# A change to a kernel

A Trainium2 kernel in raw Bass. Each change is traced through the code before it is run; then its result is given, and at the end why.

## The inputs

From the reference program:

~~~python
D_MODEL = 1024
BATCH = 1
SEQ = 512
DEPTH = 2
N_MIXERS = 2
HEAD_DIM = 64
V_DIM = 2 * HEAD_DIM
N_HEADS = D_MODEL // V_DIM
QK_WIDTH = N_HEADS * 2 * HEAD_DIM
V_WIDTH = N_HEADS * V_DIM
ROT_DIM = HEAD_DIM // 4
ROPE_THETA = 500000.0
Q_BLOCK = 128
CONV_WIDTH = 3
CONV_DIM = D_MODEL
D_FF = 4 * D_MODEL
EPS = 1e-6
N_ATTN = (DEPTH + 1) // 2
N_CONV = DEPTH // 2
N_A_LAYERS = DEPTH // 2
N_B_LAYERS = DEPTH - N_A_LAYERS
DN_ALPHA = (2 * DEPTH) ** 0.25
DN_BETA = (8 * DEPTH) ** -0.25
SSD_EXPAND = 2
SSD_D_INNER = SSD_EXPAND * D_MODEL
SSD_HEAD_DIM = 64
SSD_N_HEADS = SSD_D_INNER // SSD_HEAD_DIM
SSD_N_GROUPS = 8
SSD_HEADS_PER_GROUP = SSD_N_HEADS // SSD_N_GROUPS
SSD_D_STATE = 128
SSD_CONV = 4
SSD_CHUNK = 128
SSD_GN = SSD_N_GROUPS * SSD_D_STATE
SSD_CONV_DIM = SSD_D_INNER + 2 * SSD_GN
SSD_IN_DIM = 2 * SSD_D_INNER + 2 * SSD_GN + SSD_N_HEADS
SSD_DT_MIN = 0.001
SSD_DT_MAX = 0.1
MLA_N_HEADS = D_MODEL // 128
MLA_Q_RANK = 384
MLA_KV_RANK = 256
MLA_NOPE = 128
def setup_inputs(seed=0):
    out = dict(first_inputs(seed))
    for name, value in second_inputs(seed + 1).items():
        if name != "x":
            out[name + "_2"] = value
    return out
def setup_inputs(seed=0):
    import zlib
    import numpy as np
    out = dict(_drawn_inputs(seed))
    spreads = {}
    factors = {'attn_lambda_q2': 8.0,
     'norm_mlp_post': 3.092,
     'ssd_conv_b_2': 8.0,
     'ssd_D_2': 8.0,
     'ssd_norm_g_2': 8.0,
     'kv_norm_g_2': 8.0,
     'kv_up_k_2': 3.083,
     'q_down_proj_2': 2.676,
     'q_norm_g_2': 8.0,
     'q_up_proj_2': 2.731,
     'ffn_conv_b_2': 6.678}
    for name, (base, spread) in spreads.items():
        noise = np.random.default_rng([zlib.crc32(name.encode()), seed]).standard_normal(out[name].shape)
        drawn = base * np.exp(spread * noise) if base else spread * noise
        out[name] = __import__('jax').numpy.asarray(drawn.astype(out[name].dtype))
    for name, factor in factors.items():
        out[name] = (out[name] * factor).astype(out[name].dtype)
    return out
~~~

## The kernel

This version passes the check below. Parts that the changes do not touch are left out, as marked.

~~~python
import math
from contextlib import ExitStack, contextmanager
import numpy as np
import concourse.bass as bass
from concourse import mybir
F32 = mybir.dt.float32
F32R = mybir.dt.float32r
I32 = mybir.dt.int32
ACT = mybir.ActivationFunctionType
ALU = mybir.AluOpType
AX_X = mybir.AxisListType.X
P = 128
T = 512
TB = T // P
D = 1024
DT_ = D // P
HEADS = 8
NEG = -float(2 ** 100)
SEED = 8
# ... lines 20 to 23 left out
HALF_ROT = 8
# ... lines 25 to 72 left out
        self.slot, self.k, self.width, self.source, self.use, self.freed = slot, k, width, source, use, freed
# ... lines 74 to 76 left out
def program(nc, a, out, sections=SECTIONS):
    ctx = ExitStack()
    V, NV = vector_columns()
    C, NC = constant_columns()
    def sb(name, shape, dt=F32):
        return ctx.enter_context(nc.sbuf_tensor(name, shape, dt))
    xT = sb("xT", [P, DT_, T])
    acc = sb("acc", [P, DT_, T])
    stg_offset = -(-nc.sbuf_base // 32) * 32
    stg = sb("stg", [P, RING, SLAB])
    wl = nc.alloc_sbuf_tensor_at("wl", [P, RING, SLAB], F32R, offset=stg_offset)
    wh = sb("wh", [P, RING, SLAB], F32R)
    hh = sb("hh", [P, DT_, T], F32R)
    hl = sb("hl", [P, DT_, T], F32R)
    bf_offset = -(-nc.sbuf_base // 32) * 32 + 10 * 4 * T
    bh = sb("bh", [P, 16, T], F32R)
    bf = nc.alloc_sbuf_tensor_at("bf", [P, 5, T], F32, offset=bf_offset)
    bl = sb("bl", [P, 16, T], F32R)
    vec = sb("vec", [P, NV])
    con = sb("con", [P, C["mask"]])
    cr = sb("cr", [P, P + P + SSD_H], F32R)
# ... lines 98 to 104 stand in the diff
    ps = ctx.enter_context(nc.psum_tensor("ps", [P, 8, T], F32))
    ident, ones = con[:, C["ident"]:C["ident"] + P], con[:, C["ones"]:C["ones"] + P]
    rot2 = con[:, C["rot2"]:C["rot2"] + P]
# ... lines 108 to 120 left out
    class s:
# ... lines 122 to 146 left out
        stat_in = new("stat_in")
        stat_used = new("stat_used")
# ... lines 149 to 241 left out
        kvq_hi = new("kvq_hi")
        kvq_lo = new("kvq_lo")
# ... lines 244 to 294 left out
    for section in sections:
# ... lines 296 to 321 left out
        elif section == "mla":
# ... lines 323 to 345 left out
            st_mo = square_stage("latent attention out", a["attn_out_proj_2"][0], DT_, 4, (8,))
# ... lines 347 to 377 left out
    def load_slabs(sp, first, end, behind=None):
        for n, slab in enumerate(slabs[first:end], first):
# ... lines 380 to 383 left out
            to = stg[:, slab.slot, 0:slab.k * slab.width].rearrange("p (k c) -> p k c", k=slab.k)
            width = slab.width // len(slab.source)
            for m, source in enumerate(slab.source):
                sp.dma_start(to[:, :, m * width:(m + 1) * width], source).then_inc(s.landed[slab.slot], 16)
# ... lines 388 to 422 left out
    def multiply(pe, st, pos, i, po, xh, xl, x0, col0=0, m=P, first=True, last=True, signal=True, ready=None,
                 j0=0):
# ... lines 425 to 435 left out
    def multiply_together(pe, st, parts, i, h):
        for pos, _ in parts:
            pe.wait_ge(s.lo_done, st.at(pos, i) + 1)
        for j in range(DT_):
            h.ready(pe, j)
            for pos, po in parts:
# ... lines 442 to 453 left out
    class Dense:
        def __init__(self, st, xh, xl, parts, ready, kind, gather=None, from_parts=False, tail=0):
            self.gather, self.from_parts, self.tail = gather, from_parts, tail
            self.shift = gather == "sums"
            self.st, self.xh, self.xl, self.parts, self.ready, self.kind = st, xh, xl, parts, ready, kind
            self.tiles = len(st.slabs) // parts
            self.ring = 4 if tail else min(self.tiles, 4)
            self.bank = 4 if parts > 1 or (self.tiles > 4 and not tail) else 0
            self.full = DT_ - tail
            self.before = acc_before[0]
            acc_before[0] += self.full
            if self.shift:
                self.f0, self.sh0 = next_tally("gathered"), tally("shifted", DT_)
                self.v0 = {x: tally(x, 3) for x in ("cross_stat", "cross_var", "cross_bc")}
                self.sum_bank = 3 if parts > 1 else 7
            self.g0 = tally("sq_sum", self.full + 1 + 2 * tail) if gather else 0
# ... lines 470 to 476 stand in the diff
            if j0 == 0:
                pe.wait_ge(s.lo_done, self.st.at(n, 0) + 1)
            slab = slabs[self.st.at(n, 0)]
            for j in range(j0, end):
                w = slice(j * P, (j + 1) * P)
# ... lines 482 to 491 stand in the diff
            if not self.early:
                return n - self.ring + 1
            return max([m + 1 for m in range(n) if self.banks[m] == self.banks[n]], default=0)
        def together(self, pe):
            for n in range(self.early):
                pe.wait_ge(s.lo_done, self.st.at(n, 0) + 1)
            for j in range(DT_):
                self.ready(pe, j)
                for n in range(self.early):
                    slab = slabs[self.st.at(n, 0)]
                    w = slice(j * P, (j + 1) * P)
                    end = product(pe, ps[:, self.banks[n], :], wh[:, slab.slot, w], wl[:, slab.slot, w],
                                  self.xh[:, j, :], self.xl[:, j, :], j == 0, j == DT_ - 1)
                    if j == DT_ - 1:
                        end.then_inc(s.multiplied, 1)
                yield j
        def tensor(self, pe):
            st = self.st
            for n, i, t in self.order()[self.early:]:
                if n not in self.rows:
                    pe.wait_ge(s.acc_done, SEED + self.before + self.bank_user(n))
                x0 = 0
                for q in range(self.parts):
                    pos = t * self.parts + q
# ... lines 516 to 531 stand in the diff
            st = self.st
            if self.shift:
                return self.shifted_scalar(act)
            for n, i, t in self.order():
                hi_after(act, st, (t + 1) * self.parts - 1, i)
                if self.gather == "squares":
                    act.wait_ge(s.acc_done, n + (SEED + self.before + 1))
                    act.wait_ge(s.sq_sum, n + (SEED + self.g0))
                    act.activation(tmp[:, 4 + n % 2, :], tile(acc, n), ACT.Square).then_inc(s.acc_sq, 1)
        def shift_sum(self, pe):
            pe.wait_ge(s.gathered, self.f0 + 1)
            for b in range(TB):
                end = pe.matmul(ps[:, self.sum_bank, b:b + 1], gather[:, b * P:(b + 1) * P], ones[:, 0:1],
                                start=b == 0, stop=True, skip_group_check=True)
            end.then_inc(s.cross_stat, 1)
        def shift_spread(self, pe):
            pe.wait_ge(s.cross_var, self.v0["cross_var"] + 1)
            for b in range(TB):
# ... lines 550 to 552 left out
        def shift_mean(self, dve):
            dve.wait_ge(s.cross_stat, self.v0["cross_stat"] + 1)
            dve.tensor_scalar(half_mean, ps[:, self.sum_bank, 0:4], 1.0 / (2 * P), None, ALU.mult)\
# ... lines 556 to 562 stand in the diff
                end = dve.scalar_tensor_tensor(acc[:, n, :], xT[:, n, :], DN_ALPHA, shift, ALU.mult, ALU.subtract)
            else:
                end = dve.tensor_tensor(acc[:, n, :], acc[:, n, :], shift, ALU.subtract)
            end.then_inc(s.shifted, 1)
# ... lines 567 to 582 stand in the diff
        def shifted_sum(self, dve, n):
            k = self.square_order().index(n)
            dve.wait_ge(s.acc_sq, self.sq0 + k + 1)
            dve.wait_ge(s.sq_sum, SEED + self.g0 + k + 1)
            dve.tensor_tensor(gather2, gather2, self.square_place(k), ALU.add).then_inc(s.sq_sum, 1)
        def shifted_out(self, dve, n):
            wait_product(dve, self.st, (n % self.tiles + 1) * self.parts - 1, n // self.tiles)
# ... lines 590 to 592 left out
        def shifted_vector(self, dve):
            dve.memset(gather2, LN_EPS * D / P).then_inc(s.sq_sum, 1)
            self.shifted_out(dve, 0)
# ... lines 596 to 602 stand in the diff
            for n in (0, 1, 3):
                self.shift_tile(dve, n)
            for n, done in ((4, 2), (5, 0), (6, 1)):
# ... lines 606 to 608 left out
            for n in range(3, self.full):
# ... lines 610 to 625 left out
        def shifted_scalar(self, act):
            for n, i, t in self.order():
                hi_after(act, self.st, (t + 1) * self.parts - 1, i)
# ... lines 629 to 633 left out
        def shifted_gpsimd(self, pool):
            def low(n):
                lo_after(pool, self.st, (n % self.tiles + 1) * self.parts - 1, n // self.tiles)
            def more(k, n):
# ... lines 638 to 664 left out
        def vector(self, dve):
# ... lines 666 to 670 left out
            for j, i, t in self.order():
                wait_product(dve, st, (t + 1) * self.parts - 1, i)
# ... lines 673 to 681 left out
                if self.gather:
                    dve.wait_ge(s.acc_sq, j + (self.sq0 + 1))
                    src = tmp[:, 4 + j % 2, :]
                    dve.wait_ge(s.sq_sum, j + (SEED + self.g0 + 1))
                    dve.tensor_tensor(gather, gather, src, ALU.add).then_inc(s.sq_sum, 1)
# ... lines 687 to 694 left out
    class Up:
# ... lines 696 to 711 left out
        ahead, more = 4, 2
# ... lines 713 to 727 left out
        def vector(self, dve):
            for i in loop(dve, self.st.iters):
                for t in range(4):
# ... lines 731 to 734 left out
                    dve.tensor_tensor(tile(bl, 4 * i + t), tmp[:, 2 + t % 2, :],
# ... lines 736 to 749 left out
    class Reduction:
        count = 0
        stats = 0
        pows = 0
        def __init__(self, n, width, eps, bank, bank_in=7, squares=None):
            self.bank_in = bank_in
            self.n, self.scale, self.eps, self.bank = n, 1.0 / width, eps, bank
            self.r, self.s0, self.p = Reduction.count, Reduction.stats, Reduction.pows
            self.q0 = Reduction.sq
            Reduction.count += 1
            Reduction.stats += n
# ... lines 761 to 769 stand in the diff
            for b in range(TB):
                end = pe.matmul(ps[:, 7, b:b + 1], src[:, b * P:(b + 1) * P], ones[:, 0:1],
                                start=j == 0 and b == 0, stop=j == self.n - 1, skip_group_check=True)
            end.then_inc(s.stat_used, 1)
        def variance(self, dve):
            dve.wait_ge(s.stat_used, SEED + self.s0 + self.n)
# ... lines 776 to 780 left out
        def ready(self, eng):
            eng.wait_ge(s.bc_done, self.r + 1)
    class Deferred:
        def __init__(self, gain, layer):
# ... lines 785 to 787 left out
            self.s0 = tally("pre_stat", 1)
            self.f = tally("factor", 2)
        def square(self, act, j):
            if j > 1:
                act.wait_ge(s.pre_sum, self.a0 + j - 1)
            act.activation(tmp[:, 4 + j % 2, :], xT[:, j, :], ACT.Square).then_inc(s.pre_sq, 1)
# ... lines 794 to 800 left out
        def stat(self, pe):
            pe.wait_ge(s.pre_sum, self.a0 + DT_)
            for b in range(TB):
                end = pe.matmul(ps[:, 7, b:b + 1], gather[:, b * P:(b + 1) * P], ones[:, 0:1],
                                start=b == 0, stop=True, skip_group_check=True)
            end.then_inc(s.pre_stat, 1)
        def vector(self, dve):
            dve.wait_ge(s.pre_stat, self.s0 + 1)
# ... lines 809 to 813 left out
        def ready(self, pe, k):
            pe.wait_ge(s.h_lo, self.h + k + 1)
    class DeferredSpread:
# ... lines 817 to 820 left out
        def ready(self, pe, k):
            pe.wait_ge(s.h_lo, self.h + k + 1)
    class Plain:
# ... lines 824 to 826 left out
        def ready(self, pe, k):
            pe.wait_ge(s.h_lo, self.h + k + 1)
    class PreNorm:
# ... lines 830 to 837 left out
        def scalar(self, act):
# ... lines 839 to 845 left out
            for j in range(DT_):
                act.wait_ge(s.sq_sum, SEED + self.g0 + j)
                act.activation(tmp[:, 4 + j % 2, :], xT[:, j, :], ACT.Square).then_inc(s.acc_sq, 1)
# ... lines 849 to 860 left out
        def stat(self, pe):
            pe.wait_ge(s.const_r, 2)
            pe.wait_ge(s.sq_sum, SEED + self.g0 + DT_ + 1)
            for b in range(TB):
                end = pe.matmul(ps[:, self.BANK, b:b + 1], gather[:, b * P:(b + 1) * P], ones[:, 0:1], start=b == 0,
                                stop=True, skip_group_check=True)
            end.then_inc(s.cross_stat, 1)
# ... lines 868 to 886 left out
        def ready(self, pe, k):
            pe.wait_ge(s.h_lo, self.h + k + 1)
    class Crossing:
        STAT, SPREAD = (5, 9)
        def __init__(self, gain, layer, dense, then):
# ... lines 892 to 902 left out
            n = 2 * d.tail
            self.m0, self.e0 = tally("tail_mm", d.tail), tally("tail_acc", n)
            self.q0, self.a0 = d.sq0 + d.full, SEED + d.g0 + d.full + 1
            self.r0 = tally("cross_rstd", 2)
            self.x = tally("x", 2 * DT_)
        def number(self, half, n):
            return half * len(self.tail) + n - self.tail[0]
        def tail_products(self, pe, half):
            d = self.dense
            st, cols = d.st, half_columns(half)
            for n in self.tail:
# ... lines 914 to 916 left out
                x0 = 0
                for q in range(d.parts):
                    pos = t * d.parts + q
                    slab = slabs[st.at(pos, i)]
                    pe.wait_ge(s.lo_done, st.at(pos, i) + 1)
                    for j in range(slab.k):
                        w = slice(j * slab.width, (j + 1) * slab.width)
                        end = product(pe, po, wh[:, slab.slot, w], wl[:, slab.slot, w], d.xh[:, x0 + j, cols],
                                      d.xl[:, x0 + j, cols], x0 + j == 0, q == d.parts - 1 and j == slab.k - 1)
                        if j == slab.k - 1:
                            if half == 1:
                                end.then_inc(s.multiplied, 1)
                            elif q == d.parts - 1:
                                end.then_inc(s.tail_mm, 1)
                        yield
                    x0 += slab.k
        def bank_free(self, pe, half, n):
# ... lines 934 to 940 stand in the diff
        def head_products(self, pe, half):
            parts = self.next.head(pe)
            cols = half_columns(half)
            if half == 0:
                for k, _ in parts:
                    pe.wait_ge(s.lo_done, k + 1)
            first = self.next.first if half == 1 else len(parts)
            for some in (parts[:first], parts[first:]):
                for j in range(DT_ if some else 0):
# ... lines 950 to 957 left out
                    if some[0] is parts[0]:
                        yield j
                    elif j == 2:
                        self.next.turn_in(pe)
        def tensor(self, pe):
            for _ in self.tail_products(pe, 0):
                pass
            for n, _ in enumerate(self.tail_products(pe, 1)):
                if n == self.STAT:
                    self.stat(pe, 0)
                if n == self.SPREAD:
                    self.spread(pe, 0)
            pe.wait_ge(s.acc_done, SEED + self.dense.before + self.dense.full)
            if not self.next:
                self.stat(pe, 1)
# ... lines 973 to 980 left out
        def tail_square(self, act, half, n):
            bank, cols, k = self.bank[half, n], half_columns(half), self.number(half, n)
            act.wait_ge(s.tail_acc, self.e0 + k + 1)
            act.activation(ps[:, bank, cols], acc[:, n, cols], ACT.Square).then_inc(s.acc_sq, 1)
# ... lines 985 to 1000 left out
        def ahead(self):
            return self.next.ahead if self.next else 0
        def tail_out(self, dve, half, n):
# ... lines 1004 to 1006 left out
            else:
                wait_product(dve, d.st, (n % d.tiles + 1) * d.parts - 1, n // d.tiles)
            cols = half_columns(half)
            d.evict(dve, n, ps[:, self.bank[half, n], cols], cols).then_inc(s.tail_acc, 1)
        def tail_sum(self, dve, half, n):
            k, cols = self.number(half, n), half_columns(half)
            dve.wait_ge(s.acc_sq, self.q0 + k + 1)
# ... lines 1014 to 1066 left out
        def done(self, eng, j, half=1):
            eng.wait_ge(s.x_new, self.x + half * DT_ + j + 1)
    class SquareCrossing(Crossing):
        squares = gather
        def __init__(self, gain, layer, dense, then, factor=None):
# ... lines 1072 to 1075 left out
        def stat(self, pe, half):
            bank = self.bank[half, DT_ - 1]
            pe.wait_ge(s.sq_sum, self.a0 + self.number(half, DT_ - 1) + 1)
            for b in (2 * half, 2 * half + 1):
                end = pe.matmul(ps[:, bank, half * T // 2 + b:half * T // 2 + b + 1], gather[:, b * P:(b + 1) * P],
                                ones[:, 0:1], start=b == 2 * half, stop=True, skip_group_check=True)
            end.then_inc(s.cross_stat, 1)
# ... lines 1083 to 1099 left out
        def variance(self, dve, half):
            dve.wait_ge(s.cross_stat, self.s1 + half + 1)
            b = slice(2 * half, 2 * half + 2)
            sums = ps[:, self.bank[half, DT_ - 1], half * T // 2 + 2 * half:half * T // 2 + 2 * half + 2]
            if self.factor:
                self.factor.wait_factor(dve)
                dve.scalar_tensor_tensor(stat4[:, b], sums, 1.0 / D, r_four[:, b], ALU.mult,
                                         ALU.add).then_inc(s.cross_var, 1)
            else:
                dve.tensor_scalar(stat4[:, b], sums, 1.0 / D, EPS, ALU.mult, ALU.add).then_inc(s.cross_var, 1)
# ... lines 1110 to 1121 left out
    class LayerCrossing(Crossing):
        squares = gather2
        def __init__(self, gain, bias, layer, dense, last=False):
            super().__init__(gain, layer, dense, None if last else Plain())
            self.bias = bias
# ... lines 1127 to 1133 stand in the diff
        def bank_free(self, pe, half, n):
            super().bank_free(pe, half, n)
            if self.dense.parts == 1 and (half, n) == (1, DT_ - 1):
                pe.wait_ge(s.shifted, self.dense.sh0 + DT_)
        def stat(self, pe, half):
            bank, n0 = self.bank[half, DT_ - 1], half * T // 2
            pe.wait_ge(s.gathered, self.f1)
            pe.wait_ge(s.sq_sum, self.a0 + self.number(half, DT_ - 1) + 1)
            parts = [(gather, 0)] + [(acc[:, n, :], 0) for n in range(self.dense.summed(), DT_)] + [(gather2, 2)]
            for k, (src, to) in enumerate(parts):
                for b in range(2):
                    c = n0 + b * P
                    end = pe.matmul(ps[:, bank, n0 + to + b:n0 + to + b + 1], src[:, c:c + P], ones[:, 0:1],
                                    start=k == 0 and b == 0, stop=k > len(parts) - 3, skip_group_check=True)
            end.then_inc(s.cross_stat, 1)
        def spread(self, pe, half):
            bank = self.bank[half, DT_ - 1]
            pe.wait_ge(s.ln_small, self.l0 + 3 * half + 3)
            for src, at in ((rstd4, half), (shift_scaled, 1 - half)):
                for b in range(2):
                    c = 2 * half + b
                    end = pe.transpose(ps[:, bank, at * T // 2 + b * P:at * T // 2 + (b + 1) * P],
                                       src[:, c:c + 1].to_broadcast([P, P]), ident)
# ... lines 1157 to 1159 left out
        def high(self, act, half, j):
# ... lines 1161 to 1163 left out
            if self.next:
# ... lines 1165 to 1212 left out
    class DiffAttention:
        V_, Q_, K_, A_ = 8, 9, 10, 11
# ... lines 1215 to 1220 left out
        def score_products(self, pe, h, b, components=(0, 1)):
            for q, k in ((bh, bh), (bh, bl), (bl, bh)):
                for c in components:
                    bank, off = score_place(h, c, b)
                    rows = slice(64 * c, 64 * c + 64)
                    pe.matmul(ps[:, bank, off:off + (b + 1) * P], q[rows, self.Q_, b * P:(b + 1) * P],
                              k[rows, self.K_, 0:(b + 1) * P], start=q is bh and k is bh, stop=False,
                              skip_group_check=True)
        def score_masks(self, pe, h, blocks):
            for c, b in blocks:
                bank, off = score_place(h, c, b)
                pe.matmul(ps[:, bank, off + b * P:off + (b + 1) * P], ident_r, mask_r, start=False, stop=True,
                          skip_group_check=True).then_inc(s.scores_done, 1)
# ... lines 1234 to 1264 left out
        def rotate(self, sp, h, c):
# ... lines 1266 to 1270 left out
            for base in (0, 64):
                for half in range(2):
                    to, src = (slice(base + x * HALF_ROT, base + (x + 1) * HALF_ROT) for x in (half, 1 - half))
                    sp.dma_start(tmp[to, 3 + c, :], tmp[src, c, :]).then_inc(s.rotated[c], 16)
# ... lines 1275 to 1279 left out
        def out_transposed(self, pe, h, v_head):
            pe.wait_ge(s.v_lo, TB * v_head + TB)
# ... lines 1282 to 1285 left out
        def tensor(self, pe):
            for c in range(3):
                multiply(pe, self.st, c, 0, ps[:, 5 + c, :], hh, hl, 0,
                         ready=(lambda j: self.h.ready(pe, j), None,
# ... lines 1290 to 1294 left out
            def body(h, before):
# ... lines 1296 to 1304 left out
                else:
                    pe.wait_ge(s.v_lo, TB)
# ... lines 1307 to 1331 left out
        def raw(self, act, h, c, more=True):
# ... lines 1333 to 1440 left out
        def v_low(self, dve, h):
            dve.wait_ge(s.v_hi, TB * h + TB)
# ... lines 1443 to 1484 left out
        def ready(self, pe, k):
            pe.wait_ge(s.ot_lo, SEED + k + 1)
    class ShortConv:
# ... lines 1488 to 1505 left out
        ahead, more = 4, 2
# ... lines 1507 to 1509 left out
        def scalar(self, act):
            for j in range(DT_):
                act.wait_ge(s.stat_used, SEED + self.h.red.s0 + j - 1)
                act.activation(ps[:, 6 + j % 2, :], xT[:, j, :], ACT.Square).then_inc(s.stat_in, 1)
            for i in loop(act, 4):
                for u in range(2):
                    if i == 0 and u == 0:
                        self.h.red.ready(act)
                        act.activation(self.r, ps[:, 7, :], ACT.Copy).then_inc(s.conv_factor, 1)
                        act.activation(self.r_squared, ps[:, 7, :], ACT.Square).then_inc(s.conv_factor, 1)
# ... lines 1520 to 1526 left out
        def norm_squares(self, dve):
            red = self.h.red
            for j in range(DT_):
                dve.wait_ge(s.stat_in, red.q0 + j + 1)
                if j:
                    dve.wait_ge(s.stat_used, SEED + red.s0 + j)
                    dve.tensor_tensor(gather, gather, ps[:, 6 + j % 2, :], ALU.add).then_inc(s.stat_used, 1)
                else:
                    dve.tensor_copy(gather, ps[:, 6, :]).then_inc(s.stat_used, 1)
        def norm_sum(self, pe):
            pe.wait_ge(s.stat_used, SEED + self.h.red.s0 + DT_)
            for b in range(TB):
                end = pe.matmul(ps[:, 5, b:b + 1], gather[:, b * P:(b + 1) * P], ones[:, 0:1], start=b == 0, stop=True,
                                skip_group_check=True)
            end.then_inc(s.stat_used, 1)
# ... lines 1542 to 1576 left out
    class GatedUp:
# ... lines 1578 to 1584 left out
        ahead, more = 4, 2
# ... lines 1586 to 1631 left out
    class Latents:
        cos, sin = acc[:, 6, :], acc[:, 7, :]
        KV = 6
        Q_BANK = (3, 1, 2)
        scale = (MLA_NOPE + MLA_ROPE) ** -0.5
        q_scale = oss
        def __init__(self, st, h):
            self.st, self.h = st, h
            self.kv = Reduction(2, KV_RANK, EPS, 6)
# ... lines 1641 to 1643 left out
        def tensor(self, pe):
            def rows(j):
                if j == 5:
                    for n in range(2):
                        self.kv.stat(pe, n)
            pe.wait_ge(s.kvq_copied, 2)
            multiply(pe, self.st, 4, 0, ps[:, 1, :], hh, hl, 0, ready=rows)
# ... lines 1651 to 1664 left out
        def spread(self, pe):
            pe.wait_ge(s.cross_rstd, self.v0["cross_rstd"] + 1)
            for b in range(TB):
                end = pe.transpose(ps[:, 6, b * P:(b + 1) * P], rstd4[:, b:b + 1].to_broadcast([P, P]), ident)
# ... lines 1669 to 1676 stand in the diff
            return [(self.st.at(pos, 0), ps[:, pos, :]) for pos in range(4)]
        def q_high(self, act, j):
            act.activation(hh[:, j, :], ps[:, self.Q_BANK[j], :], ACT.Copy, scale=v("q_g", j)).then_inc(s.kvq_hi, 1)
        def scalar(self, act):
# ... lines 1681 to 1687 stand in the diff
            act.wait_ge(s.ang_done, 16)
            act.activation(self.cos, tmp[:, 3, :], ACT.Sin).then_inc(s.tab_done, 1)
# ... lines 1690 to 1696 stand in the diff
            for j in range(2):
                act.wait_ge(s.kvq_norm, j + 1)
                act.activation(bh[:, self.KV + j, :], acc[:, j, :], ACT.Copy).then_inc(s.kvq_hi, 1)
            wait_product(act, self.st, 5, 0)
            self.q_high(act, 2)
            act.wait_ge(s.kr_done, 3)
# ... lines 1703 to 1709 stand in the diff
                act.activation(hl[other, 5 + e, :], acc[other, 2, :], ACT.Copy, scale=0.0).then_inc(s.kr_zero, 1)
        def q_low(self, dve, n, j):
            dve.wait_ge(s.kvq_hi, n)
            dve.scalar_tensor_tensor(hl[:, j, :], ps[:, self.Q_BANK[j], :], v("q_g", j), hh[:, j, :].bitcast(F32),
                                     ALU.mult, ALU.subtract).then_inc(s.kvq_lo, 1)
        def vector(self, dve):
# ... lines 1716 to 1738 left out
            dve.wait_ge(s.stat_used, SEED + self.kv.s0 + 2)
# ... lines 1740 to 1749 left out
            for j in range(2):
                dve.wait_ge(s.kvq_hi, 3 + j)
                dve.tensor_tensor(bl[:, self.KV + j, :], acc[:, j, :], bh[:, self.KV + j, :].bitcast(F32),
                                  ALU.subtract).then_inc(s.kvq_lo, 1)
# ... lines 1754 to 1758 left out
            for e in range(2):
                rows = slice(64 * e, 64 * e + 64)
                dve.wait_ge(s.kvq_hi, 6 + e)
                dve.tensor_tensor(hl[rows, 5 + e, :], acc[rows, 2, :], hh[rows, 5 + e, :].bitcast(F32),
                                  ALU.subtract).then_inc(s.kvq_lo, 1)
        def query_variance(self, dve):
            dve.wait_ge(s.stat_used, SEED + self.q.s0 + 3)
# ... lines 1766 to 1769 left out
            dve.wait_ge(s.m_scale, 1)
        def gpsimd(self, pool):
            split.lo(pool, self.st.end)
# ... lines 1773 to 1778 stand in the diff
        QN, QR, KN, A_ = 8, 9, 10, 12
        V_ = (11, 15)
        WHERE = {3: (0, 0), 2: (1, 0), 0: (1, 384), 1: (2, 0)}
# ... lines 1782 to 1785 left out
        def __init__(self, st, lat):
            self.st, self.lat = st, lat
# ... lines 1788 to 1801 left out
        def project_key(self, pe, h):
            multiply(pe, *self.weights("key", h), ps[:, 6, :], bh, bl, Latents.KV)
# ... lines 1804 to 1822 left out
        def scores(self, pe, h):
            pe.wait_ge(s.m_lo, 2 * h + 2)
            pe.wait_ge(s.m_r_lo, h // 2 + 1)
            for b in (3, 2, 0, 1):
# ... lines 1827 to 1829 left out
                product(pe, po, bh[:, self.QN, q], bl[:, self.QN, q], bh[:, self.KN, 0:n], bl[:, self.KN, 0:n],
# ... lines 1831 to 1833 left out
                product(pe, po, bh[:, self.QR, q], bl[:, self.QR, q], hh[:, kr, 0:n], hl[:, kr, 0:n],
# ... lines 1835 to 1838 left out
        def values(self, pe, h):
            pe.wait_ge(s.m_v_lo, 4 * (h // 2) + 4)
            pe.wait_ge(s.m_out_lo, h + SEED)
            for kt in range(TB):
                t, off = TRI[kt]
                w, k = slice(off, off + (TB - kt) * P), slice(kt * P, (kt + 1) * P)
                v = self.V_[h % 2]
                end = product(pe, ps[:, 3, kt * P:T], bh[:, v, k], bl[:, v, k],
                              bh[:, self.A_ + t, w], bl[:, self.A_ + t, w], kt == 0, kt == TB - 1)
# ... lines 1848 to 1851 left out
        def tensor(self, pe):
            pe.wait_ge(s.kvq_lo, 4)
            self.project_key(pe, 0)
            pe.wait_ge(s.kvq_lo, 5)
            pe.wait_ge(s.kr_done, 1)
            self.project_rope(pe, 0)
            self.lat.query_sums(pe)
            self.project_nope(pe, 0)
            self.turn(pe, 0)
            pe.wait_ge(s.cross_var, self.lat.v0["cross_var"] + 2)
# ... lines 1862 to 1867 stand in the diff
                self.scores(pe, h)
# ... lines 1869 to 1874 stand in the diff
                    self.project_nope(pe, h + 1)
                    self.project_key(pe, h + 1)
                self.probs_turned(pe, h)
                if h % 2 and more:
# ... lines 1879 to 1886 stand in the diff
                bank, off = self.WHERE[b]
                w = (b + 1) * P
                act.activation(self.prob[:, POFF[b]:POFF[b] + w], ps[:, bank, off:off + w], ACT.Exp,
# ... lines 1890 to 1909 left out
        def value_views(self):
            for n, bank in enumerate(self.V_BANK):
                for e in range(2):
                    src = ps[:, bank, :].rearrange("p (b e c) -> p b e c", b=2, e=2)[:, :, e, :]
                    to = [x[:, self.V_[e], n * 256:(n + 1) * 256].rearrange("p (b c) -> p b c", b=2) for x in (bh, bl)]
                    yield src, to[0], to[1]
        def v_hi(self, act, p):
            wait_product(act, *self.weights("value", p))
            for src, hi, _ in self.value_views():
                act.activation(hi, src, ACT.Copy).then_inc(s.m_v_hi, 1)
# ... lines 1920 to 1922 left out
        def scalar(self, act):
# ... lines 1924 to 1928 left out
            for h in range(HEADS):
# ... lines 1930 to 1934 left out
                more = h < HEADS - 1
# ... lines 1936 to 1963 left out
        def low(self, dve, h, n, t, src):
            dve.wait_ge(s.m_hi, 2 * h + n + 1)
            dve.tensor_tensor(bl[:, t, :], src, bh[:, t, :].bitcast(F32), ALU.subtract).then_inc(s.m_lo, 1)
        def v_low(self, dve, p):
            for n, (src, hi, lo) in enumerate(self.value_views()):
                dve.wait_ge(s.m_v_hi, 4 * p + 2 * (n // 2) + 2)
                dve.tensor_tensor(lo, src, hi.bitcast(F32), ALU.subtract).then_inc(s.m_v_lo, 1)
# ... lines 1971 to 1986 left out
        def out_lo(self, dve, h):
            dve.wait_ge(s.m_out_hi, h + 1)
            dve.tensor_tensor(tile(bl, h), ps[:, 3, :], tile(bh, h).bitcast(F32), ALU.subtract).then_inc(s.m_out_lo, 1)
        def vector(self, dve):
# ... lines 1991 to 1996 left out
            for h in range(HEADS):
# ... lines 1998 to 2002 left out
                more = h < HEADS - 1
# ... lines 2004 to 2015 left out
        def ready(self, pe, k):
# ... lines 2017 to 2020 left out
    class StepSizes:
# ... lines 2022 to 2025 left out
        ahead, more = 4, 1
# ... lines 2027 to 2105 left out
    class Ssd:
# ... lines 2107 to 2118 left out
        def project(self, pe, i, pos, ready=None):
# ... lines 2120 to 2186 left out
        def tensor(self, pe):
            out = self.out.together(pe)
            def fill(steps):
                for _ in range(steps):
                    next(out, None)
# ... lines 2192 to 2289 left out
        def y_square(self, act, i, p):
            j = i + self.g0
            act.wait_ge(s.y_gate, 2 * j + p + 1)
            if p:
                if j:
                    act.wait_ge(s.y_norm, 2 * j)
                act.activation(ps[:, 7, :], self.y[p], ACT.Square).then_inc(s.y_sq, 1)
                return
            act.wait_ge(s.y_stat, 2 * j + SEED)
            act.activation(tmp[:, 5, :], self.y[p], ACT.Square).then_inc(s.y_sq, 1)
# ... lines 2300 to 2488 left out
        def gpsimd(self, pool):
            if self.i0 == 0:
                lo_after(pool, self.st, 5, 0)
            for i in range(4):
                ahead = i + 1 - self.i0 < self.st.iters
# ... lines 2494 to 2505 left out
        def ready(self, pe, k):
# ... lines 2507 to 2573 left out
    def add(step):
        steps.append(step)
        return step
    x, h, d = None, None, None
    for n, section in enumerate(sections):
# ... lines 2579 to 2594 left out
        elif section == "conv":
            hid = hidden_before[0]
            crossing.next = add(ShortConv(st_conv, h))
            d = add(Dense(st_cout, bh, bl, 1, hidden_ready(hid), "copy", "squares", tail=2))
            crossing = add(SquareCrossing("mix_post", 1, d, next_input))
            x, h = crossing.done, crossing.then
        elif section.startswith("mlp"):
            layer = int(section[-1])
            norm = h
            for half in range(2):
# ... lines 2605 to 2607 left out
                if half == 0:
                    crossing.next = first
                kind = ("copy",) if half == 0 else ("add", "squares", False, 1)
                d = add(Dense(down, bh, bl, 2, hidden_ready(hid), *kind))
            crossing = add(SquareCrossing("mlp_post", layer, d, next_input, factor=norm))
            x, h = crossing.done, crossing.then
        elif section.startswith("ffn"):
            layer = int(section[-1])
            for half in range(2):
# ... lines 2617 to 2619 left out
                if half == 0:
                    crossing.next = first
                kind = ("residual",) if half == 0 else ("add", "sums", False, 1)
                d = add(Dense(down, bh, bl, 2, hidden_ready(hid), *kind))
            h = crossing = add(LayerCrossing("ln_ffn_g", "ln_ffn_b", layer, d, last=last))
            x = h.done
# ... lines 2626 to 2632 stand in the diff
            sizes = add(StepSizes(st_dt, st_ssd[0][0]))
            crossing.next = sizes
            for half in range(2):
# ... lines 2636 to 2642 stand in the diff
    with nc.Block() as block:
        @block.sync
        def _(sp):
# ... lines 2646 to 2653 left out
        def _(pool):
            for sem in (s.sq_sum, s.bank_free, s.conv_read, s.acc_done, s.stat_used, s.squared, s.ot_lo, s.m_out_lo, s.sc_conv, s.z_silu, s.decay_done,
# ... lines 2656 to 2660 left out
        def _(act):
# ... lines 2662 to 2664 left out
        def _(dve):
# ... lines 2666 to 2668 left out
        def _(pe):
# ... lines 2670 to 2676 left out
def packed_vectors(x):
    at, n = vector_columns()
    rows = np.zeros((n, P), np.float32)
# ... lines 2680 to 2726 left out
        for half in range(2):
# ... lines 2728 to 2748 left out
~~~

## The check

Each version is built for the chip and then run in the instruction-level simulator with its race detector on. The run must end, and the outputs must be finite and agree with the reference within bounds. A version can fail by a data race, a semaphore race, a deadlock, NaN or inf, wrong values, a read of memory that it has not written, or a refusal by the build. The simulator fills memory that was never written with NaN and refuses most reads of bytes that still belong to an earlier tile.

## Change 1, to the kernel above

~~~diff
--- before.py
+++ after.py
@@ -98,7 +98,6 @@
     positions = sb("positions", [P, T], I32)
     tmp = sb("tmp", [P, 6, T])
     cb = sb("cb", [P, 3, T])
-    diag = sb("diag", [P, T])
     sm = sb("sm", [P, 64])
     fac = sb("fac", [P, 12])
     ln = sb("ln", [P, 16])
@@ -470,7 +469,7 @@
             self.sq0 = tally("acc_sq", self.full + 2 * tail) if gather else 0
         def order(self):
             return [(n, n // self.tiles, n % self.tiles) for n in range(self.full)]
-        early, rows = 0, {}
+        early, rows, ahead = 0, {}, False
         def part(self, pe, n, end):
             self.rows = dict(self.rows)
             j0 = self.rows.get(n, 0)
@@ -482,10 +481,10 @@
                 product(pe, ps[:, self.banks[n], :], wh[:, slab.slot, w], wl[:, slab.slot, w], self.xh[:, j, :],
                         self.xl[:, j, :], j == 0, False)
             self.rows[n] = end
-        def begin(self, count, banks):
-            self.early, self.banks = count, banks
+        def begin(self, count, banks, ahead=False):
+            self.early, self.banks, self.ahead = count, banks, ahead
         def summed(self):
-            return TB if self.early else self.full
+            return TB if self.ahead else self.full
         def bank_of(self, n):
             return self.banks[n] if self.early else self.bank + n % self.ring
         def bank_user(self, n):
@@ -516,16 +515,16 @@
                     multiply(pe, st, pos, i, ps[:, self.bank_of(n), :], self.xh, self.xl, x0, first=q == 0,
                              last=q == self.parts - 1, ready=self.between(pe, n, x0), j0=self.rows.get(n, 0))
                     x0 += st.slabs[pos][0]
-                if self.shift and self.early and n == self.early + len(self.rows) // 2:
+                if self.shift and self.ahead and n == self.early + len(self.rows) // 2:
                     self.shift_sum(pe)
         def between(self, pe, n, x0):
             if n == 0:
                 return lambda j: self.ready(pe, x0 + j)
-            if self.shift and self.early and n == self.early + len(self.rows):
+            if self.shift and self.ahead and n == self.early + len(self.rows):
                 return lambda j: self.shift_spread(pe) if j == 2 else None
-            if self.shift and not self.early and n == 2 and x0 == 0:
+            if self.shift and not self.ahead and n == 2 and x0 == 0:
                 return lambda j: self.shift_sum(pe) if j == 5 else None
-            if self.shift and not self.early and n == 3 and x0 == 0:
+            if self.shift and not self.ahead and n == 3 and x0 == 0:
                 return lambda j: self.shift_spread(pe) if j == 0 else None
             return None
         def scalar(self, act):
@@ -556,7 +555,7 @@
                 .then_inc(s.cross_var, 1)
             dve.wait_ge(s.cross_bc, self.v0["cross_bc"] + 1)
         def shifts(self):
-            return (2, 3, 4, 5, 0, 1, 6, 7) if self.early else (2, 0, 1, 3, 4, 5, 6, 7)
+            return (2, 3, 4, 5, 0, 1, 6, 7) if self.ahead else (2, 0, 1, 3, 4, 5, 6, 7)
         def shift_tile(self, dve, n):
             shift = ps[:, self.sum_bank, :]
             if self.kind == "residual" and n > 1:
@@ -567,16 +566,16 @@
         def wait_shift(self, eng, n):
             eng.wait_ge(s.shifted, self.sh0 + self.shifts().index(n) + 1)
         def square_order(self):
-            return ([2, 3, 0, 1] if self.early else [2, 0, 1, 3]) + list(range(4, self.full))
+            return ([2, 3, 0, 1] if self.ahead else [2, 0, 1, 3]) + list(range(4, self.full))
         def square_place(self, k):
-            return ps[:, ((0, 1) if self.parts > 1 else (2, 3) if self.early else (5, 6))[k % 2], :]
+            return ps[:, ((0, 1) if self.parts > 1 else (2, 3) if self.ahead else (5, 6))[k % 2], :]
         def shifted_square(self, act, n):
             k = self.square_order().index(n)
             if n > 1:
                 act.wait_ge(s.acc_done, SEED + self.before + n + 1)
             else:
                 self.wait_shift(act, n)
-            if self.early and k == 0:
+            if self.ahead and k == 0:
                 act.wait_ge(s.acc_done, SEED + self.before + TB)
             act.wait_ge(s.sq_sum, SEED + self.g0 + k)
             act.activation(self.square_place(k), acc[:, n, :], ACT.Square).then_inc(s.acc_sq, 1)
@@ -596,7 +595,7 @@
             self.shifted_out(dve, 1)
             self.shift_mean(dve)
             dve.wait_ge(s.gathered, self.f0 + 1)
-            if self.early:
+            if self.ahead:
                 return self.shifted_vector_early(dve)
             self.shift_tile(dve, 2)
             self.shifted_out(dve, 2)
@@ -761,9 +760,9 @@
             Reduction.pows += 1
             Reduction.sq += squares or n
         sq = 0
-        def square(self, act, j, src):
+        def square(self, act, j, src, to):
             act.wait_ge(s.stat_used, SEED + self.s0 + j - 1)
-            act.activation(tmp[:, 4 + j % 2, :], src, ACT.Square).then_inc(s.stat_in, 1)
+            act.activation(tmp[:, to, :], src, ACT.Square).then_inc(s.stat_in, 1)
         def stat(self, pe, j):
             pe.wait_ge(s.stat_in, self.q0 + j + 1)
             src = tmp[:, 4 + j % 2, :]
@@ -934,7 +933,7 @@
             d = self.dense
             users = [m + 1 for m in range(d.full) if d.bank_of(m) == self.bank[half, n]]
             pe.wait_ge(s.acc_done, SEED + d.before + max(users, default=1))
-            if d.shift and d.parts == 1 and not d.early:
+            if d.shift and d.parts == 1 and not d.ahead:
                 for k in range(d.full - 2, d.full):
                     if self.bank[half, n] == 5 + k % 2:
                         pe.wait_ge(s.sq_sum, SEED + d.g0 + k + 2)
@@ -1127,7 +1126,7 @@
             self.s1, self.v1, self.b1 = (dense.v0[x] + 1 for x in ("cross_stat", "cross_var", "cross_bc"))
             self.n, self.l0 = tally("norm", 4 * DT_), tally("ln_small", 6)
             self.f1 = dense.f0 + dense.summed()
-            if dense.early:
+            if dense.ahead:
                 self.STAT, self.SPREAD = 11, 15
             tally("gathered", dense.summed())
             self.h = 0 if last else self.then.h
@@ -1669,8 +1668,11 @@
             end.then_inc(s.cross_bc, 1)
         def query_sums(self, pe):
             pe.wait_ge(s.cross_var, self.v0["cross_var"] + 1)
-            for j in range(3):
-                self.q.stat(pe, j)
+            pe.wait_ge(s.stat_used, SEED + self.q.s0 + 2)
+            for b in range(TB):
+                end = pe.matmul(ps[:, 7, b:b + 1], tmp[:, 4, b * P:(b + 1) * P], ones[:, 0:1], start=b == 0, stop=True,
+                                skip_group_check=True)
+            end.then_inc(s.stat_used, 1)
         ahead, more = 4, 2
         first = 4
         def head(self, pe):
@@ -1681,7 +1683,7 @@
             split.hi(act, self.st.end)
             for j in range(2):
                 act.wait_ge(s.kvq_copied, j + 1)
-                self.kv.square(act, j, acc[:, j, :])
+                self.kv.square(act, j, acc[:, j, :], 4 + j)
             self.h.done(act, DT_ - 1)
             act.wait_ge(s.ang_done, 9)
             act.activation(self.sin, tmp[:, 2, :], ACT.Sin).then_inc(s.tab_done, 1)
@@ -1690,7 +1692,7 @@
             split.hi(act, self.st.end + LEAD)
             wait_product(act, self.st, 4, 0)
             for j in range(2):
-                self.q.square(act, j, ps[:, self.Q_BANK[j], :])
+                self.q.square(act, j, ps[:, self.Q_BANK[j], :], 4 + j)
             act.wait_ge(s.lat_step, 2)
             for j in range(2):
                 self.q_high(act, j)
@@ -1703,7 +1705,7 @@
             for e in range(2):
                 rows = slice(64 * e, 64 * e + 64)
                 act.activation(hh[rows, 5 + e, :], acc[rows, 2, :], ACT.Copy).then_inc(s.kvq_hi, 1)
-            self.q.square(act, 2, ps[:, self.Q_BANK[2], :])
+            self.q.square(act, 2, ps[:, self.Q_BANK[2], :], 5)
             for e in range(2):
                 other = slice(64 - 64 * e, 128 - 64 * e)
                 act.activation(hh[other, 5 + e, :], acc[other, 2, :], ACT.Copy, scale=0.0).then_inc(s.kr_zero, 1)
@@ -1773,6 +1775,11 @@
             pool.wait_ge(s.cross_var, self.v0["cross_var"] + 1)
             pool.tensor_tensor(rstd4, stat4, half4, ALU.pow).then_inc(s.cross_rstd, 1)
             split.lo(pool, self.st.end + LEAD)
+            for j in (1, 2):
+                pool.wait_ge(s.stat_in, self.q.q0 + j + 1)
+                if j == 2:
+                    pool.wait_ge(s.stat_used, SEED + self.q.s0 + 1)
+                pool.tensor_tensor(tmp[:, 4, :], tmp[:, 4, :], tmp[:, 5, :], ALU.add).then_inc(s.stat_used, 1)
             pool.wait_ge(s.cross_var, self.v0["cross_var"] + 2)
             pool.tensor_tensor(orstd, ovar, half4, ALU.pow).then_inc(s.cross_rstd, 1)
     class LatentAttention:
@@ -1862,6 +1869,10 @@
             self.project_value(pe, 0)
             pe.wait_ge(s.kvq_lo, 7)
             pe.wait_ge(s.kr_zero, 4)
+            out = self.out.together(pe)
+            def fill(rows):
+                for _ in range(rows):
+                    next(out)
             for h in range(HEADS):
                 if h:
                     pe.wait_ge(s.m_at_lo, 3 * h)
@@ -1869,6 +1880,8 @@
                 if h:
                     self.values(pe, h - 1)
                 more = h < HEADS - 1
+                if not more:
+                    fill(2)
                 if h % 2 and more:
                     self.turn(pe, h // 2 + 1)
                 if more:
@@ -1879,8 +1892,10 @@
                     self.project_value(pe, h // 2 + 1)
                 elif h + 2 < HEADS:
                     self.project_rope(pe, h // 2 + 1)
+            fill(2)
             pe.wait_ge(s.m_at_lo, 3 * HEADS)
             self.values(pe, HEADS - 1)
+            fill(4)
         def exps(self, act, h):
             for n, b in enumerate((3, 2, 0, 1)):
                 act.wait_ge(s.m_negmax, 4 * h + MAXED[b])
@@ -2626,7 +2641,8 @@
         elif section == "mla":
             crossing.next = add(Latents(st_lat, h))
             lat = add(LatentAttention(st_mla, crossing.next))
-            d = add(Dense(st_mo, bh, bl, 1, lat.ready, "residual", "sums", tail=2))
+            d = lat.out = add(Dense(st_mo, bh, bl, 1, lat.ready, "residual", "sums", tail=2))
+            d.begin(2, (5, 6, 0, 1, 2, 3))
             h = crossing = add(LayerCrossing("ln_mix_g", "ln_mix_b", 1, d))
             x = h.done
         elif section == "ssd":
@@ -2636,7 +2652,7 @@
                 ssd = add(Ssd(st_ssd[half][0], half, sizes, d))
                 kind = ("residual", None, True) if half == 0 else ("add", "sums", False, 2)
                 d = ssd.out = add(Dense(st_ssd[half][1], bh, bl, 1, ssd.ready, *kind))
-                d.begin(3, ((3, 4, 5, 6, 3, 4, 5, 6), (0, 1, 2, 3, 4, 5))[half])
+                d.begin(3, ((3, 4, 5, 6, 3, 4, 5, 6), (0, 1, 2, 3, 4, 5))[half], half == 1)
             h = crossing = add(LayerCrossing("ln_mix_g", "ln_mix_b", 0, d))
             x = h.done
     steps.append(Finish(x))
~~~

### Trace

1. The hunks in order.
 - `diag` ([P, T] SBUF) goes.
 - `Dense` gains `ahead`. `summed`, `tensor`, `between`, `shifts`, `square_order`, `square_place`, `shifted_square`, `shifted_vector`, `bank_free` and `LayerCrossing` test it in place of `early`.
 - `Reduction.square` takes a target `to`.
 - `query_sums` becomes one group of four matmuls from `tmp[:, 4]` into bank 7.
 - `Latents.scalar` passes targets 4, 5 and 5.
 - `Latents.gpsimd` gains two adds on tmp 4/5 that increment `stat_used`.
 - `LatentAttention.tensor` gains `out.together` and `fill` of 2, 2 and 4.
 - The mla `Dense` calls `begin(2, (5, 6, 0, 1, 2, 3))`.
 - The ssd `begin` gets `half == 1`.

2. `diag`: does anything still name it? No printed line does; the spreads shown use `pe.transpose(... to_broadcast ...)`. Left-out lines cannot be searched. Every buffer with a computed offset (`wl`, `bf`) stands earlier, so only later addresses move, downward by 2 KiB.

3. ssd behaviour. Half 0 has `gather` None, so `shift` is false and each changed test that it reaches is behind `shift`. Half 1 has `ahead` true, as `early` was true before. Both stay as they were.

4. `ahead` as an attribute name: `Crossing.ahead()` reads `self.next.ahead`, and `next` is Latents, ShortConv, StepSizes, a first Up or a first GatedUp, never a Dense. No clash is visible.

5. `stat_used` in Latents. `q` has n = 3, so three increments are reserved. Old: three by PE. New: Pool, Pool, PE. `query_variance` waits `SEED + q.s0 + 3`, and the total matches. Can Pool's first increment mix with kv's two PE ones? Write K = SEED + q.s0, taking q constructed directly after kv, so K is kv complete. ACT's q square 0 waits K-1, square 1 waits K. Pool j=1 waits `stat_in >= q.q0 + 2`, which square 1 raises after K. So kv's increments are complete before Pool's, and the counts are K+1 (Pool), K+2 (Pool), K+3 (PE after waiting K+2). Every increment is ordered.

6. tmp 4 and 5 hazards.
 - Square 0 into tmp 4: last read by kv.stat(0), whose increment is K-1, which is waited.
 - Square 1 into tmp 5: last read by kv.stat(1), K, waited.
 - Square 2 into tmp 5: waits `SEED + s0 + 2 - 1` = K+1, Pool's first add, which has read tmp 5 and written tmp 4.
 - Pool j=2 waits square 2 and K+1, its own earlier add, so the Trainium skill's caution about consecutive Pool instructions reading each other's bytes is met by a wait as well as by matching partitions.
 - PE reads tmp 4 after K+2.
 Sum = sq0 + sq1 + sq2, all columns of T. Pool operands are SBUF fp32 and legal.

7. Bank 7 in `query_sums`: `start=b == 0` clears the bank's bits, then columns 1 to 3 overwrite. The kv sums there were read before `cross_var` +1, and that wait is retained. With all three squares in one source, a single pass is the complete sum.

8. Does Pool's new wait lock up? Pool sits after `split.lo(pool, self.st.end + LEAD)` and before the wait for `cross_var` +2. That count always depended on square 2, through query_sums and query_variance. No Pool instruction lies between, so nothing Pool later produces is newly required earlier. ACT's square 2 now needs Pool's add instead of PE's stat(0), which loosens the chain. No cycle.

9. `together` by hand. early = 2, DT_ = 8, yields j = 0..7. Calls: 2 at h = 7, 2 after the loop, 4 after `values(7)`: eight `next` calls exactly, no StopIteration. j = 7 emits both `multiplied` increments before its yield. Readiness: j=0,1 follow `values(6)`, which itself waited `m_out_lo >= 6 + SEED`. j=2,3 concern heads 2 and 3. j=4..7 come after `values(7)`, so head 7's output does not wait on a product queued behind it.

10. The `multiplied` count: the last st_mla weights are project_nope(7) and project_key(7) at h = 6, value pair 3 at h = 5, rope pair 3 at h = 4. All precede the fill, so slab order is kept; tiles 0 and 1 then come before 2..5.

11. Are banks 5 and 6 free at h = 7? Key goes to bank 6 (`project_key`). `scores(7)` waits `m_lo >= 16`, both lows of head 7, each behind its `m_hi`; so PSUM reads of key 7 and nope 7 are over. `values(6)` waits `m_v_lo >= 16`, all four value pairs read. `scores(6)` waited `m_r_lo >= 4`, the last rope. Scores use banks 0 to 2, values bank 3. The bank of the turned probabilities stands in left-out lines. The wait `m_at_lo >= 3*h` placed before `scores(h)` fits their sharing the score banks, but it does not prove it. project_nope and project_key are absent at h = 7, which is where the first fill stands.

12. `lo_done` for out slabs 0 and 1 is now needed before `probs_turned(7)`. If ACT or Pool split them only after work on head 7's probabilities, PE would wait for ever. The splits in the attention's `scalar` and `gpsimd` are left out; the printed `split.hi(act, self.st.end + LEAD)` in Latents shows splits running LEAD past a stage, and LEAD's value is not printed. Left open.

13. Tiles 2..5 in banks 0..3: `bank_user` gives 0, all banks being distinct. Prior users: bank 3 held head outputs, and ready(7) in `together` follows `m_out_lo` for head 7, as its printed use suggests. Banks 0..2 are behind `m_at_lo >= 24`. PE issues in order after these waits. Closed.

14. Squares of the out Dense go to banks 5 and 6 (`ahead` false). Is tile 0 (bank 5) or tile 1 (bank 6) still there? The first square is n = 2 and waits `acc_done >= SEED + before + 3`; DVE evicts 0, 1, then 2, so both are gone. Later squares are behind it on ACT. PE writes nothing more in 5 or 6 until the tail, whose `bank_free` waits the tile users by `bank_of` and, since `not d.ahead`, `sq_sum` for k = 4 and 5 (k=5: memset 1 plus six adds = 7 = k+2). Those adds are the last reads of the two banks.

15. shift_sum and shift_spread: order()[2:] starts at n = 2, so `between` gives shift_sum at j = 5 of tile 2 and shift_spread at j = 0 of tile 3, once each. shift_sum needs `gathered` +1, fed from tiles already multiplied; shift_spread needs `cross_var`, which DVE raises before tile 2 is evicted. No cycle. `summed()` is 6, as before, so tallies agree. `tensor`'s own shift_sum is off with `ahead` false, so no double issue.

16. Weighing: no printed line yields a fault. The riskiest new access is the early product into banks 5 and 6 during head 7. Bank 6 is closed by `pe.wait_ge(s.m_lo, 2 * h + 2)`; the square reuse by the `acc_done` wait in `shifted_square`. What remains rests on unseen lines: the split timing (a deadlock if late) and the turned probabilities' banks. The forecast is a pass.

Verdict before the run: it passes the check (chance of passing: 77 in 100).

### Result

The version failed with a data race.

~~~text
PsumBankConflict: PSUM bank conflict (core 0): Activation READ(ps) and the earlier DVE READ(ps) both use PSUM bank 2, partitions 0-31, and nothing orders them: the earlier instruction is DVE instruction #1584 and engine Activation is only synchronized with DVE instructions through #1583.
Prior Instruction I-9150 : DVE TensorScalarPtr wait:S[kvq_hi]>=5 out=[dt.float32r@hl_set+1024:[[4096, 128], [1, 512]]] in=[dt.float32@ps_set+1024:[[4096, 128], [1, 512]], dt.float32@vec_set+287:[[705, 128], [1, 1]], dt.float32@hh_set+1024:[[4096, 128], [1, 512]]] op0=AluOpType.mult reverse0=False op1=AluOpType.subtract reverse1=False apply_transpose=False is_tensor_scalar_addr=False is_scalar_tensor_tensor=True is_tensor_tensor_scan=False negate_second_output=False  update:S[kvq_lo]++1
Current Instruction I-5269 : ACT Activation wait:S[stat_used]>=20 out=[dt.float32@tmp_set+2560:[[3072, 128], [1, 512]]] in=[dt.float32@ps_set+1024:[[4096, 128], [1, 512]], 0, 1, 0] func=ActivationFunctionType.Square  update:S[stat_in]++1
~~~

## Trying a fix

DVE's `q_low` for j = 2 waits `kvq_hi >= 5` and reads bank 2 (`ps` + 1024) into `hl` + 1024. ACT's third query square waits `stat_used >= 20` and reads the same bank into tmp 5. Before the change that count came from PE's `self.q.stat(pe, 0)`, and PE had passed `pe.wait_ge(s.kvq_lo, 5)`, the increment of this `q_low`. The change raises it with Pool's first `stat_used` add, which waits only for squares 0 and 1. `q_high(act, 2)` releases this `q_low` and stands before the square on ACT, and nothing orders the two readers, so they may meet. Two engines reading one bank and quadrant collide, as the Trainium skill's page on PSUM says. ACT must wait for `kvq_lo >= 5`. A wait on Pool would do too, but ACT is the reader. Squares 0 and 1 precede, on ACT, the `q_high` calls that release their `q_low`.

~~~diff
--- before.py
+++ after.py
@@ -1706,4 +1706,5 @@
                 rows = slice(64 * e, 64 * e + 64)
                 act.activation(hh[rows, 5 + e, :], acc[rows, 2, :], ACT.Copy).then_inc(s.kvq_hi, 1)
+            act.wait_ge(s.kvq_lo, 5)
             self.q.square(act, 2, ps[:, self.Q_BANK[2], :], 5)
             for e in range(2):
~~~

The fifth `kvq_lo` increment is that of `q_low` for j = 2, so ACT's third query square reads bank 2 only afterwards. The wait adds no cycle: the old square 2 depended on the same count through PE, and `q_high(act, 2)` stands earlier on ACT. No count or space changes. The remaining risk is a fault hidden behind this one, in the early out products: the time at which their slabs are split, or banks 5 and 6 in left-out lines. A pass is likelier than not. Chance of passing: 79 in 100.

The patched version passed the check.

The run confirms that waiting for `kvq_lo >= 5` cures the race; the patched version was not run on a chip. Square 2 no longer overlaps `q_low(2)` on bank 2, which it could not safely do, and the change is otherwise kept whole. That the fifth `kvq_lo` increment is the one from `q_low(2)` rests partly on left-out calls, though the forecast states it as fact. No hunk was run alone, so none is proven by itself.

## Why change 1 failed

The Trainium skill's PSUM page decides the case: two different engines on one bank and quadrant collide, reads against reads included. Overlapping ScalarE and VectorE reads raised `PSUM_COLLISION` with mostly wrong data there, so a chip is exposed whenever these two overlap. Before the change `pe.wait_ge(s.kvq_lo, 5)`, placed ahead of `self.lat.query_sums(pe)`, protected the square through PE's first query increment.

The trace in hindsight. Step 6 fell short. Its orders on tmp 4 and 5 hold, but it took square 2 only as a writer of tmp 5 and never examined its source, `ps[:, self.Q_BANK[2], :]`. Step 8 came closest, saying that "Pool's add instead of PE's stat(0)" "loosens the chain", but it asked only about a cycle and not what the old increment had carried.

The printed code gave the warning: `q_low` names the same bank, and the waits inside the Pool loop are on `stat_in` and its own `stat_used`, not on `kvq_lo`.

Step 16 was false where it said that no printed line yields a fault, and its forecast of a pass was wrong; it ranked banks 5 and 6 as the riskiest. The item left open in step 12, a late split causing deadlock, did not occur in the patched version, which keeps the early products.

To carry over. When a semaphore increment moves to another engine, list the waits the old engine had passed before raising it, and check that every waiter still gets, by some path, each of those orders that it needs, including for the PSUM banks it reads, since two engines' reads of one bank and quadrant also collide when they overlap in time.
